# A change to a kernel

A Trainium2 kernel in raw Bass. Each change is traced through the code before it is run; then its result is given, and at the end why.

## The inputs

From the reference program:

~~~python
D_MODEL = 1024
BATCH = 1
SEQ = 1024
DEPTH = 1
CHUNK = 64
N_MIXERS = 3
N_HEADS = 16
HEAD_DIM = D_MODEL // N_HEADS
Q_BLOCK = 128
SG_CHUNK = 128
SG_WIDTH = D_MODEL
SG_GROUPS = 8
SG_GROUP_DIM = SG_WIDTH // SG_GROUPS
CONV_WIDTH = 31
D_FF = 4 * D_MODEL
N_A = (DEPTH + 2) // N_MIXERS
N_B = (DEPTH + 1) // N_MIXERS
N_C = DEPTH // N_MIXERS
EPS = 1e-6
D_MIX = D_MODEL
D_POOL = D_MIX // 4
POOL_WINDOWS = (2, 4, 8, 16)
N_POOL_GROUPS = len(POOL_WINDOWS)
POOL_GROUP = D_POOL // N_POOL_GROUPS
D_RWKV = D_MIX - D_POOL
HEAD_SIZE = 64
N_RWKV_HEADS = D_RWKV // HEAD_SIZE
D_DECAY_LORA = 64
D_AAA_LORA = 64
D_GATE_LORA = 128
D_RWKV_IN = 3 * D_RWKV + D_DECAY_LORA + D_AAA_LORA + D_GATE_LORA
D_IN = D_POOL + D_RWKV_IN
N_GROUPS = 4
EXPERTS_PER_GROUP = 8
N_EXPERTS = N_GROUPS * EXPERTS_PER_GROUP
TOP_K = 2
D_EXPERT = D_MODEL // 4
ROW_BLOCK = 128
LN_EPS = 1e-5
LNX_EPS = 64e-5
DEEPNORM_ALPHA = (2.0 * DEPTH) ** 0.25
DEEPNORM_BETA = (8.0 * DEPTH) ** -0.25
def setup_inputs(seed=0):
    out = dict(first_inputs(seed))
    for name, value in second_inputs(seed + 1).items():
        if name != "x":
            out[name + "_2"] = value
    return out
def setup_inputs(seed=0):
    import zlib
    import numpy as np
    out = dict(_drawn_inputs(seed))
    spreads = {}
    factors = {'norm_mix': 4.219,
     'fox_q_norm': 5.695,
     'fox_k_norm': 6.257,
     'a0_2': 4.622,
     'k_k_2': 23.644,
     'k_a_2': 3.193,
     'lnx_b_2': 28.92,
     'ln1_b_2': 3.768,
     'router_group_b_2': 4.998,
     'router_expert_b_2': 7.635,
     'ln2_b_2': 5.52,
     'w_up_2': 4.148,
     'lnx_g_2': 3.401}
    for name, (base, spread) in spreads.items():
        noise = np.random.default_rng([zlib.crc32(name.encode()), seed]).standard_normal(out[name].shape)
        drawn = base * np.exp(spread * noise) if base else spread * noise
        out[name] = __import__('jax').numpy.asarray(drawn.astype(out[name].dtype))
    for name, factor in factors.items():
        out[name] = (out[name] * factor).astype(out[name].dtype)
    return out
~~~

## The kernel

This version passes the check below. Parts that the changes do not touch are left out, as marked.

~~~python
from contextlib import ExitStack
import concourse.bass as bass
from concourse import mybir
F32 = mybir.dt.float32
BF16 = mybir.dt.bfloat16
I32 = mybir.dt.int32
U32 = mybir.dt.uint32
ALU = mybir.AluOpType
ACT = mybir.ActivationFunctionType
AX = mybir.AxisListType
P = 128
S = 1024
D = 1024
TT = S // P
KT = D // P
NB = 512
# ... lines 17 to 22 left out
class Scope:
    def __init__(self, nc, tag):
        self.nc, self.tag, self.stack = nc, tag, ExitStack()
# ... lines 26 to 30 left out
    def sb(self, name, shape, dt=F32):
        return self.stack.enter_context(self.nc.sbuf_tensor(f"{self.tag}_{name}", shape, dt))
    def ps(self, name, shape, dt=F32):
        return self.stack.enter_context(self.nc.psum_tensor(f"{self.tag}_{name}", shape, dt))
    def sem(self, name):
        handle = self.stack.enter_context(self.nc.semaphore(f"{self.tag}_{name}"))
        USED.append(handle)
        return handle
# ... lines 39 to 53 left out
    ident = scope.sb("ident", [P, P])
    ones = scope.sb("ones", [P, P])
    cumul = scope.sb("cumul", [P, P])
# ... lines 57 to 73 left out
        last = nc.tensor.matmul(pmod[:, m:m + 1], lhsT=acc[m // KT][:, (m % KT) * P:(m % KT + 1) * P],
                                rhs=ones[:, 0:1], start=True, stop=True)
# ... lines 76 to 117 left out
        ps = s.ps("ps", [P, 8, NB])
# ... lines 119 to 134 left out
        x_in = [s.sem(f"x_in{t}") for t in range(TT)]
# ... lines 136 to 138 left out
        xn_act, xn_dve, turned, taken_a, taken_v = (s.sem(n) for n in "xn_act xn_dve turned taken_a taken_v".split())
# ... lines 140 to 143 left out
        gain_in, mm, taken, part, squared, summed = (s.sem(n) for n in "gain_in mm taken part squared summed".split())
# ... lines 145 to 207 left out
                def turn(r):
                    half, c = r // KT, r % KT
                    if c == 0:
                        pe.wait_ge(xn_act, 2 * (half + 1))
                        pe.wait_ge(xn_dve, 2 * (half + 1))
                    if r >= TB:
                        pe.wait_ge(taken_v if r % 2 else taken_a, (r - TB) // 2 + 1)
                    for j in range(HT):
                        last = nc.tensor.transpose(ps[:, r % TB, j * P:(j + 1) * P], xn[:, half * HT + j, c * P:(c + 1) * P], ident[:])
                    last.then_inc(turned, 1)
# ... lines 218 to 541 left out
        logits = [s.sb("logits_long", [P, 2, S]), s.sb("logits_short", [P, 2, NB])]
# ... lines 543 to 551 left out
        turn = s.ps("turn", [P, 2, NB])
# ... lines 553 to 557 left out
        turned = [s.sem("turned0"), s.sem("turned1")]
# ... lines 559 to 838 left out
def finish_pass(nc, dve, C, gate, xres, t1, ended, base, copied):
    m1, m5, m6, m7, m2, m4, m3 = (C[:, i, :] for i in range(7))
    done = [0]
# ... lines 842 to 845 left out
    def row(c, t, n, from_step):
        cs = slice(n * NB, (n + 1) * NB)
        dve.wait_ge(ended, from_step)
        scaled = step(nc.vector.tensor_tensor(c, c, gate[:, cs], ALU.mult))
# ... lines 850 to 879 left out
def stage_out_mlp(nc, main, tail, early, w1, w2, w_head, xres, ada_acc, b_ada, cols, modc, gates, ones, ident):
# ... lines 881 to 885 left out
    with Scope(nc, "mlp") as s:
# ... lines 887 to 891 left out
        ps = s.ps("ps", [P, 8, NB])
        w1s = early.rearrange("p (n k c) -> p n k c", n=2, k=KT)
        hT = main[:, :, 2 * D:3 * D]
# ... lines 895 to 924 left out
        mm, gated, added = s.sem("mm"), s.sem("gated"), s.sem("added")
        out_taken, out_part, out_cols, out_tokens = (s.sem(n) for n in "out_taken out_part out_cols out_tokens".split())
        sq_done, var_ok, root, rstd_ok, xn_done, turned, h_taken = (
            s.sem(n) for n in "sq_done var_ok root rstd_ok xn_done turned h_taken".split())
        x_turned, x_taken, head_in = s.sem("x_turned"), s.sem("x_taken"), s.sem("head_in")
        w1_in = [s.sem(f"w1_in{n}") for n in range(2)]
        w2_in = [s.sem(f"w2_in{n}") for n in range(4)]
        up, down, taken, part, squared = s.sem("up"), s.sem("down"), s.sem("taken"), s.sem("part"), s.sem("squared")
# ... lines 933 to 987 left out
        with nc.Block() as block:
# ... lines 989 to 1031 left out
            def _(pe):
# ... lines 1033 to 1115 left out
                def down_product(g, j, name):
# ... lines 1117 to 1121 left out
                    T, S = down_sum[j % 2][0:3], down_sum[j % 2][3]
# ... lines 1123 to 1253 left out
            def _(dve):
                def sums_of(n):
                    A11, A12, A21, A22 = (w1s[:, n % 2, k0:k0 + HK, f * P:(f + 1) * P]
                                          for f, k0 in ((0, 0), (0, HK), (1, 0), (1, HK)))
                    S = [sums[n % 2][:, i, :].rearrange("p (k f) -> p k f", k=HK) for i in range(4)]
# ... lines 1259 to 1309 left out
                def down_sums(g, j, i, x):
                    at = FPAIRS * g + j
                    T, S = down_sum[j % 2][0:3], down_sum[j % 2][3]
# ... lines 1313 to 1463 left out
PAIRS = 6
# ... lines 1465 to 1467 left out
WIN = 64
# ... lines 1469 to 1476 left out
        self.sem, self.names = sem, names.split()
# ... lines 1478 to 1483 left out
        self.up = scope.sb("up", [P, 3, P])
# ... lines 1485 to 1488 left out
def stage_pool(nc, main, tail, early, head_cols, pool_w, inv_count, lora_in, gate, xres, y_dram, ident, pre, A):
    PAD = 16
    LORA, POOLED = (3, 2), (1, 0)
    GROUP_ORDER = LORA + POOLED
    with Scope(nc, "pool") as s:
# ... lines 1494 to 1497 left out
        ps = s.ps("ps", [P, 8, NB])
        ws = early.rearrange("p (n k c) -> p n k c", n=4, k=KT)
        xT = main[:, :, 2 * D:3 * D]
# ... lines 1501 to 1505 left out
        c_in, blank_ready, blanked, pre_in = s.sem("c_in"), s.sem("blank_ready"), s.sem("blanked"), s.sem("pre_in")
        mm, copied, cleared, ended = s.sem("mm"), s.sem("copied"), s.sem("cleared"), s.sem("ended")
        x_turned, x_taken, v, mapped, pooled, scaled, lora, bent = (
# ... lines 1509 to 1511 left out
        with nc.Block() as block:
# ... lines 1513 to 1595 left out
            def _(dve):
                step = [0]
                def done(ins):
                    step[0] += 1
                    ins.then_inc(v, 1)
                    dve.wait_ge(v, step[0])
# ... lines 1602 to 1608 left out
                def pool_sums(half, n):
                    hi = PAD + (half + 1) * NB
                    dve.wait_ge(copied, place(half, n) + 1)
                    src, dst, lag, start = z[:, n, :], acc[:, 0, :], 1, PAD + half * (NB - PAD)
                    for level in range(2 + 2 * n):
# ... lines 1614 to 1618 left out
                        else:
                            done(nc.vector.tensor_tensor(dst[:, lo:hi], src[:, lo:hi], src[:, lo - lag:hi - lag], ALU.add))
                            src, dst, lag = dst, acc[:, (level + 1) % 2, :], 2 * lag
# ... lines 1622 to 1643 left out
def stage_rwkv(nc, ps, main, tail, early, pre, w_rkv, lora_up, ln_rows, lora_in, w_mix, ident):
    UT = 2 * P
    UNITS = PAIRS * WPAIRS
    NW = UT // WIN
# ... lines 1648 to 1650 left out
    with Scope(nc, "rwkv") as s:
        ws, up, par_all, gains, cst, head_of, keep = pre.ws, pre.up, pre.par_all, pre.gains, pre.cst, pre.head_of, pre.keep
        xT, mixT = main[:, :, 2 * D:3 * D], main[:, :, 0:D]
# ... lines 1654 to 1686 left out
        stats = s.sb("stats", [P, 4, 6])
        mv = s.sb("mv", [P, 4, 2])
# ... lines 1689 to 1716 left out
        def rows(e):
# ... lines 1718 to 1738 left out
        with nc.Block() as block:
# ... lines 1740 to 2022 left out
            def _(act):
                def body(q, col, new_pair, prev, win, nxt):
# ... lines 2025 to 2028 left out
                    def copy(steps, dst, src):
                        nc.scalar.copy(dst, src).then_inc(steps.sem, 1)
# ... lines 2031 to 2133 left out
            def _(dve):
                tt, ts, stt = nc.vector.tensor_tensor, nc.vector.tensor_scalar, nc.vector.scalar_tensor_tensor
                copy, rec, put = nc.vector.tensor_copy, nc.vector.reciprocal, nc.vector.copy_predicated
# ... lines 2137 to 2285 left out
                ts(halves, par_all[:], 0.5, None, ALU.mult).then_inc(cleared, 1)
                ts(rest_ka, par_all[:], -0.5, 1.0, ALU.mult, ALU.add).then_inc(cleared, 1)
                tt(rk_all, head_of[:].unsqueeze(1).to_broadcast([P, UNITS, 2]),
                   par_all[:].rearrange("p (u n) -> p u n", n=NPAR)[:, :, R_K:R_K + 1].to_broadcast([P, UNITS, 2]),
                   ALU.mult).then_inc(cleared, 1)
# ... lines 2291 to 2305 stand in the diff
EXPERTS = GROUPS * PER_GROUP
D_EXP = D // 4
LOGITS = GROUPS + EXPERTS
# ... lines 2309 to 2311 left out
ROWS = BLOCKS * P
FAR = 1e30
# ... lines 2314 to 2320 stand in the diff
        self.tok = scope.sb("tok", [P, TT])
        self.row = scope.sb("row", [P, 6, EXPERTS])
# ... lines 2323 to 2327 left out
        self.ei = scope.sb("ei", [P, 2, TT])
        self.pos = scope.sb("pos", [P, 2, TT])
# ... lines 2330 to 2336 stand in the diff
    row, oh, ei, pos = routing.row, routing.oh, routing.ei, routing.pos
    with Scope(nc, "mixr") as s:
        stats = s.sb("stats", [P, 2, 6])
# ... lines 2340 to 2345 stand in the diff
        g4 = s.sb("g4", [P, 3, GROUPS])
        em = s.sb("em", [P, EXPERTS])
        e32 = s.sb("e32", [P, EXPERTS])
        both = s.sb("both", [P, TT, EXPERTS])
# ... lines 2350 to 2353 left out
        c_in, g_in = s.sem("c_in"), s.sem("g_in")
        mm, mm_taken, v, root_ready, rooted, h_ready, h_out = (s.sem(n) for n in
                                                               "mm mm_taken vector_step root_ready rooted h_ready h_out".split())
        turned, taken, logit, lg_taken, both_ready, counted, pos_taken, total = (
            s.sem(n) for n in "turned taken logit lg_taken both_ready counted pos_taken total".split())
# ... lines 2359 to 2364 stand in the diff
            @block.sync
            def _(sp):
# ... lines 2367 to 2374 stand in the diff
                    sp.dma_start(h_dram[t * P:(t + 1) * P, :], hres[:, t, :]).then_inc(h_out, 16)
                sp.wait_ge(h_out, 16 * TT)
                sp.wait_ge(g_in, 32 * AHEAD)
            @block.tensor
            def _(pe):
                def mix(t, n, ks):
                    for k in ks:
                        last = nc.tensor.matmul(ps[:, 2 * (t % 2) + n, :], lhsT=mixT[:, k, t * P:(t + 1) * P], rhs=ws[:, k, n * NB:(n + 1) * NB],
# ... lines 2383 to 2401 stand in the diff
                    pe.wait_ge(both_ready, t + 1)
                    if t:
                        pe.wait_ge(pos_taken, 2 * t)
                    out = ps[:, 7, t * EXPERTS:(t + 1) * EXPERTS]
                    last = nc.tensor.matmul(out, lhsT=cumul[:], rhs=both[:, t, :], start=True, stop=(t == 0))
                    if t:
                        last = nc.tensor.matmul(out, lhsT=ones[:], rhs=sums[:, t, :], start=False, stop=True)
                    if t == TT - 1:
                        last = nc.tensor.matmul(ps[:, 7, TT * EXPERTS:(TT + 1) * EXPERTS], lhsT=ones[:], rhs=sums[:, TT, :],
                                                start=True, stop=True)
                    last.then_inc(counted, 1)
                def first_rows(t):
                    pe.wait_ge(slotted, t + 1)
                    if t >= TT - 2:
                        pe.wait_ge(taken, 2 * TT)
                    for c in range(2):
# ... lines 2418 to 2444 stand in the diff
                    last = nc.tensor.matmul(ps[:, 5, a * EXPERTS:(a + 1) * EXPERTS], lhsT=routing.lane[:, a, :], rhs=acc[:],
# ... lines 2446 to 2448 left out
            def _(act):
                def take(t):
                    act.wait_ge(turned, t + 1)
# ... lines 2452 to 2456 left out
                for t in range(TT):
                    if t:
                        take(t - 1)
                    act.wait_ge(root_ready, t + 1)
                    nc.scalar.activation(mv[:, 2:3], mv[:, 2:3], ACT.Sqrt).then_inc(rooted, 1)
                take(TT - 1)
                act.wait_ge(exp_in, 2)
# ... lines 2464 to 2469 stand in the diff
            @block.vector
            def _(dve):
                step = [0]
                tt, ts, stt, red, ttr = (nc.vector.tensor_tensor, nc.vector.tensor_scalar, nc.vector.scalar_tensor_tensor,
                                         nc.vector.tensor_reduce, nc.vector.tensor_tensor_reduce)
                def done(ins):
                    step[0] += 1
                    ins.then_inc(v, 1)
                    dve.wait_ge(v, step[0])
                def normalise(t):
                    b = 2 * (t % 2)
                    h = hres[:, t, :]
                    dve.wait_ge(mm, t + 1)
# ... lines 2483 to 2489 stand in the diff
                    done(ts(scratch, vals, best, 1000.0, ALU.is_lt, ALU.mult))
                    done(ttr(out=scratch, in0=scratch, in1=iota, scale=1.0, scalar=3e38, op0=ALU.add, op1=ALU.min, accum_out=index))
                    done(ts(onehot, iota, index, None, ALU.is_equal))
                iota_g, iota_e, iota_p = cnt[:, IG:IG + GROUPS], cnt[:, IE:IE + EXPERTS], cnt[:, IOTA:IOTA + P]
                def route(t):
                    dve.wait_ge(logit, t + 1)
                    tt(lg[:, t, :], ps[:, 6, 40 * t:40 * t + LOGITS], br[:], ALU.add).then_inc(lg_taken, 1)
                    dve.wait_ge(lg_taken, t + 1)
                    gl, el = lg[:, t, 0:GROUPS], lg[:, t, GROUPS:]
                    first_max(gl, iota_g, g4[:, 0, :], top[:, t, 0:1], top[:, t, 3:4], g4[:, 1, :])
                    done(ts(gx[:, t, :], gl, top[:, t, 0:1], None, ALU.subtract))
                    by_group = em[:].rearrange("p (g e) -> p g e", g=GROUPS)
                    done(tt(by_group, el.rearrange("p (g e) -> p g e", g=GROUPS),
                            g4[:, 1, :].unsqueeze(2).to_broadcast([P, GROUPS, PER_GROUP]), ALU.mult))
                    done(ts(g4[:, 2, :], g4[:, 1, :], -1.0, FAR, ALU.add, ALU.mult))
                    done(tt(by_group, by_group, g4[:, 2, :].unsqueeze(2).to_broadcast([P, GROUPS, PER_GROUP]), ALU.add))
                    first_max(em[:], iota_e, e32[:], top[:, t, 1:2], ei[:, 0, t:t + 1], oh[:, 0, t, :])
                    done(stt(out=em[:], in0=oh[:, 0, t, :], scalar=-3.0 * FAR, in1=em[:], op0=ALU.mult, op1=ALU.add))
                    first_max(em[:], iota_e, e32[:], top[:, t, 2:3], ei[:, 1, t:t + 1], oh[:, 1, t, :])
                    done(tt(both[:, t, :], oh[:, 0, t, :], oh[:, 1, t, :], ALU.add))
                    tt(sums[:, t + 1, :], sums[:, t, :], both[:, t, :], ALU.add).then_inc(both_ready, 1)
                    done(tt(toh[:, :, t, :], oh[:, :, t, :], tok[:, t:t + 1].unsqueeze(2).to_broadcast([P, 2, EXPERTS]), ALU.mult))
                def find_slot(t):
                    dve.wait_ge(both_ready, TT if t == TT - 1 else t + 1)
                    dve.wait_ge(counted, t + 1)
                    if 0 < t < TT - 1:
                        dve.wait_ge(found, t)
                        if t == 1:
# ... lines 2518 to 2523 stand in the diff
                        dve.wait_ge(pos_taken, 2 * t + c + 1)
                    if t >= 2:
                        dve.wait_ge(found, t - 1)
                    for c in range(2):
                        ts(slot[:, c, t % 2, :], iota_p, pos[:, c, t:t + 1], None, ALU.is_equal).then_inc(slotted_half, 1)
                    dve.wait_ge(slotted_half, 2 * t + 2)
                    dve.sem_inc(slotted, 1)
# ... lines 2531 to 2533 left out
                done(nc.vector.memset(row[:, 2, :], 1.0))
# ... lines 2535 to 2554 stand in the diff
                dve.wait_ge(rows_spread, 1)
# ... lines 2556 to 2562 stand in the diff
    with Scope(nc, "ex") as s:
        QD = D // 4
        idx = s.sb("idx", [P, NW, 4], I32)
        xT = s.sb("xT", [P, 2, D])
        sil = s.sb("sil", [P, 2, D_EXP])
        hid = s.sb("hid", [P, 2, D_EXP])
        hT = s.sb("hT", [P, 2, 2, P])
        y = s.sb("y", [P, 2, D])
        yg = room.rearrange("p (r c) d -> p r c d", c=2)
        mv = s.sb("mv", [P, TT, 4])
# ... lines 2573 to 2579 left out
        cnt, row, blk, soft, gx, in_more, ob = (routing.cnt, routing.row, routing.blk, routing.soft, routing.gx, routing.in_more, routing.ob)
        ps = s.ps("ps", [P, 2 * RING, NB])
        plist, pg, ph, py = (ps[:, 2 * n:2 * n + 2, :] for n in range(4))
# ... lines 2583 to 2585 left out
        pipe, more = Ring(), Ring()
        for ring, tag in ((pipe, "p"), (more, "o")):
# ... lines 2588 to 2590 left out
        x_in = [s.sem(f"x_in{n}") for n in range(NW)]
# ... lines 2592 to 2598 left out
        r_in, g_in = s.sem("r_in"), [s.sem(f"g_in{n}") for n in range(RING)]
        weighed, scaled, summed, added, centre, squared, rooted, inverse, shifted, ready, stored = (s.sem(n) for n in (
# ... lines 2601 to 2606 left out
        with nc.Block() as block:
            @block.sync
            def _(sp):
                def load(b, n):
                    sp.dma_start(gu[n], w_gu[b]).then_inc(w_in[n], 16)
                    sp.dma_start(dn[n], w_d[b]).then_inc(w_in[n], 16)
# ... lines 2613 to 2615 left out
                    sp.dma_start(y_rows[b], y[:, n % 2, :]).then_inc(y_out[n % 2], 16)
                for n in range(2):
# ... lines 2618 to 2624 stand in the diff
                    for n in range(NW):
                        store(NW * j + n, n)
# ... lines 2627 to 2643 left out
                for t in range(TT):
                    sp.wait_ge(ready, t + 1)
                    sp.dma_start(out_rows[t * P:(t + 1) * P, :], hres[:, t, :]).then_inc(stored, 16)
                sp.wait_ge(stored, 16 * TT)
            @block.gpsimd
            def _(pool):
                def gather(b, n, index):
                    nc.gpsimd.tensor_copy(idx[:, n, :].unsqueeze(2), tok_of_row[:, :, index]).then_inc(idx_ready, 1)
                    pool.wait_ge(idx_ready, b - NW + 1)
                    pool.sem_inc(gate, 1)
                    for a in range(4):
# ... lines 2655 to 2661 stand in the diff
                                                     ).then_inc(x_in[n], 16)
                pool.wait_ge(place_known, 1)
                for n in range(2 * TT):
                    nc.gpsimd.tensor_scalar(place_of[:, n, :], cnt[:, IOTA:IOTA + P], routing.place[:, n // TT, n % TT:n % TT + 1], None,
                                            ALU.is_equal).then_inc(placed, 1)
                with pool.Fori(1, EXPERTS // NW) as j:
                    for n in range(NW):
                        pool.wait_ge(pipe.x_turned, NW * j + n - NW + 1)
# ... lines 2670 to 2689 left out
                pool.sem_inc(gate, 1)
                pool.wait_ge(dest_known, 1)
                for t in range(TT):
                    if t >= RING:
                        pool.wait_ge(summed, t - RING + 1)
                    for c in range(2):
                        nc.gpsimd.indirect_dma_start(out=yg[:, t % RING, c, :], out_offset=None, in_=y_dram,
                                                     in_offset=bass.IndirectOffsetOnAxis(ap=dest[:, c, t:t + 1], axis=0)
# ... lines 2698 to 2706 stand in the diff
                def turn_h(ring, b, n):
                    for j in range(2):
                        last = nc.tensor.transpose(ph[:, n % 2, j * P:(j + 1) * P], hid[:, n % 2, j * P:(j + 1) * P], ident[:])
                    last.then_inc(ring.h_turned, 1)
# ... lines 2711 to 2716 left out
                FIRST, REST = range(0, 5), range(5, KT)
                def p_up_first(b, n, turn):
                    pe.wait_ge(w_in[n], 32 * turn)
                    pe.wait_ge(pipe.x_turned, b + 1)
                    pe.wait_ge(pipe.hidden, b + 1)
                    up(pipe, b, n, FIRST)
# ... lines 2723 to 2731 left out
                def weigh_rows(t):
# ... lines 2733 to 2735 left out
                    for half in range(2):
                        for c in range(2):
                            last = nc.tensor.matmul(ps[:, 2 * (t % RING) + half, :], lhsT=diag[:, c, t, :],
                                                    rhs=yg[:, t % RING, c, half * NB:(half + 1) * NB], start=(c == 0), stop=(c == 1))
                    last.then_inc(summed, 1)
                pe.sem_inc(pipe.gated, 2)
# ... lines 2742 to 2749 stand in the diff
                        p_up_first(b + 1, (n + 1) % NW, j + 1 + (n + 1) // NW)
                        p_turn_h(b, n)
                        up(pipe, b + 1, (n + 1) % NW, REST)
# ... lines 2753 to 2788 left out
            def _(act):
# ... lines 2790 to 2793 left out
                def p_silu(b, n):
                    act.wait_ge(pipe.gated, b + 3)
                    act.wait_ge(pipe.hidden, b + 1)
                    silu(pipe, b, n)
                def p_take_y(b, n, turn):
                    act.wait_ge(pipe.downed, b + 3)
                    act.wait_ge(y_out[n % 2], 16 * turn)
                    take_y(pipe, b, n)
# ... lines 2802 to 2808 stand in the diff
                        p_silu(b + 1, n + 1)
                        p_take_y(b, n, 2 * j + n // 2 + 1)
# ... lines 2811 to 2823 left out
                for t in range(TT):
# ... lines 2825 to 2827 left out
                    nc.scalar.activation(xT[:, t % 2, :], hres[:, t, :], ACT.Square, bias=mv[:, t, 1:2],
                                         accum_out=mv[:, t, 2:3]).then_inc(squared, 1)
                    act.wait_ge(squared, t + 1)
                    nc.scalar.activation(mv[:, t, 3:4], mv[:, t, 2:3], ACT.Sqrt, bias=eps[:], scale=1.0 / D).then_inc(rooted, 1)
            @block.vector
            def _(dve):
                def turn_x(ring, n):
                    nc.vector.transpose(xT[:, n % 2, :].rearrange("p (k t j) -> p t k j", k=KT, t=4),
                                        xg[:, n, :].rearrange("p (t k j) -> p t k j", t=4, k=KT)).then_inc(ring.x_turned, 1)
                def p_turn_x(b, n, turn):
                    dve.wait_ge(x_in[n], 64 * turn)
                    dve.wait_ge(pipe.gated, b + 1)
                    turn_x(pipe, n)
                def hidden(ring, b, n):
                    nc.vector.tensor_tensor(hid[:, n % 2, :], pg[:, n % 2, D_EXP:], sil[:, n % 2, :], ALU.mult
                                            ).then_inc(ring.hidden, 1)
                def take_h(ring, b, n):
                    nc.vector.tensor_copy(hT[:, n % 2, :, :].rearrange("p a b -> p (a b)"), ph[:, n % 2, 0:2 * P]
                                          ).then_inc(ring.h_taken, 1)
                def take_y(ring, b, n):
                    nc.vector.tensor_copy(y[:, n % 2, 0:NB], py[:, 0, :]).then_inc(ring.y_taken_v, 1)
                def p_hidden(b, n):
                    dve.wait_ge(pipe.silu, b + 1)
                    dve.wait_ge(pipe.h_turned, b + 1)
                    hidden(pipe, b, n)
# ... lines 2853 to 2868 left out
                def done(ins):
                    steps[0] += 1
                    ins.then_inc(late, 1)
                    dve.wait_ge(late, steps[0])
# ... lines 2873 to 2878 stand in the diff
                        limits.unsqueeze(1).to_broadcast([P, EXPERTS, MAX_MORE]), ALU.is_gt))
                done(red(row[:, 1, :], more_of, AX.X, ALU.add))
                done(nc.vector.tensor_tensor_scan(row[:, 3, :], row[:, 2, :], row[:, 1, :], 0.0, ALU.mult, ALU.add))
                done(tt(row[:, 4, :], row[:, 3, :], row[:, 1, :], ALU.subtract))
# ... lines 2883 to 2894 left out
                done(ts(blk[:, 1], turns[:], 0.5, None, ALU.is_gt))
                done(tt(blk[:, 0], blk[:, 0], blk[:, 1], ALU.mult))
                done(tt(blk[:, 2], blk[:, 0], ei[:], ALU.add))
# ... lines 2898 to 2904 stand in the diff
                done(red(ob[:, 0:OVERFLOW], ble, AX.X, ALU.add))
                done(ts(ob[:, 0:OVERFLOW], ob[:, 0:OVERFLOW], float(EXPERTS - 1), None, ALU.min))
                done(nc.vector.tensor_copy(ob[:, OVERFLOW:], row[:, 3, EXPERTS - 1:]))
                nc.vector.tensor_copy(over[:], ob[0:1, :]).then_inc(over_known, 1)
# ... lines 2909 to 2921 left out
                for t in range(TT):
                    for c in range(2):
                        nc.vector.tensor_scalar(diag[:, c, t, :], ident[:], wgt[:, c, t:t + 1], None, ALU.mult).then_inc(weighed, 1)
                nc.vector.memset(eps[:], LN_EPS).then_inc(scaled, 1)
                dve.sem_inc(pipe.h_taken, 2)
                dve.sem_inc(pipe.y_taken_v, 1)
# ... lines 2928 to 2934 stand in the diff
                        p_turn_x(b + 2, (n + 2) % NW, j + 1 + (n + 2) // NW)
                        p_take_h(b, n)
                        p_hidden(b + 1, n + 1)
# ... lines 2938 to 2982 left out
def first_program(nc, A, scope, xres, f_rows, consts):
    ident, ones, cumul = consts
    main = scope.sb("main", [P, TT, QKV])
# ... lines 2986 to 2992 left out
    with Scope(nc, "h1") as h:
        hT = h.sb("hT", [P, KT, S])
# ... lines 2995 to 2997 left out
    tail = scope.sb("tail", [P, 7 * NB])
# ... lines 2999 to 3003 left out
def second_program(nc, A, scope, main, tail, early, gates, norm, xres, h_dram, y_dram, out_rows, consts):
    ident, ones, cumul = consts
    with Scope(nc, "mixing") as x:
        with Scope(nc, "pre") as p:
            pre = Early(p, norm.rearrange("p t h -> p (t h)")[:, 0:PAIRS * WPAIRS * NPAR])
            stage_pool(nc, main, tail, early, A["head_cols"], A["pool_w"], A["inv_count"], gates, gates[:, 1, :], xres, y_dram, ident, pre, A)
            ps = x.ps("ps", [P, 8, NB])
            stage_rwkv(nc, ps, main, tail, early, pre, A["w_rkv"], A["lora_up"], A["ln1"], gates, A["w_mix"], ident)
        dest = scope.sb("dest", [P, 2, TT], I32)
        wgt = scope.sb("wgt", [P, 2, TT])
# ... lines 3014 to 3026 stand in the diff
def chunks(w, n):
    k, m = w.shape
    return w.reshape(k // P, P, m // n, n).transpose(2, 1, 0, 3)
def layouts_second(np, I):
# ... lines 3031 to 3046 left out
    up = np.zeros((PAIRS, P, 3, P), np.float32)
# ... lines 3048 to 3054 left out
    src, dst = a[:, None] % WIN, a[None, :WIN]
# ... lines 3056 to 3062 left out
    keep = np.broadcast_to((t[:2 * P] % WIN != 0).astype(np.float32), (P, 2 * P))
    return {
        "w_head": chunks(head, P).transpose(1, 0, 2, 3), "head_cols": head_cols, "pool_w": pool_w, "inv_count": inv_count,
# ... lines 3066 to 3075 stand in the diff
        "b_router": np.concatenate([I["router_group_b_2"][0], I["router_expert_b_2"][0]]),
# ... lines 3077 to 3082 stand in the diff
    wi = I["fox_w_in"][0]
    return {
        "x": I["x"][0],
# ... lines 3086 to 3096 left out
def kernel(**inputs):
# ... lines 3098 to 3100 left out
    I = {k: np.asarray(v) for k, v in inputs.items()}
    L = {**layouts_first(np, I), **layouts_second(np, I), **layouts_third(np, I)}
    nc = _bacc.Bacc("TRN2", target_bir_lowering=False, num_devices=1)
    arrays, A = {}, {}
    for name, a in L.items():
        a = np.ascontiguousarray(a)
        arrays[f"in_{name}"] = a
        A[name] = nc.dram_tensor(f"in_{name}", a.shape, mybir.dt.from_np(a.dtype), kind="ExternalInput").ap()
    out = nc.dram_tensor("out_0", (1, S, D), F32, kind="ExternalOutput").ap()
    h_rows = nc.dram_tensor("h_rows", (S, D), F32, kind="Internal").ap()
    f_rows = nc.dram_tensor("f_rows", (HEADS, S), F32, kind="Internal").ap()
    y_rows = nc.dram_tensor("y_rows", (ROWS, D), F32, kind="Internal").ap()
    USED.clear()
    with Scope(nc, "all") as g:
        consts = constants(nc, g)
        xres = g.sb("xres", [P, TT, D])
        main, tail, early, gates, norm = first_program(nc, A, g, xres, f_rows, consts)
# ... lines 3118 to 3121 left out
~~~

## The check

Each version is built for the chip and then run in the instruction-level simulator with its race detector on. The run must end, and the outputs must be finite and agree with the reference within bounds. A version can fail by a data race, a semaphore race, a deadlock, NaN or inf, wrong values, a read of memory that it has not written, or a refusal by the build. The simulator fills memory that was never written with NaN and refuses most reads of bytes that still belong to an earlier tile. The race detector takes semaphore waits and drains, with what follows from them, as order. Queue order serves between TensorE's matmuls and transposes, except in the row-tile case below; on another engine it does not order a compute instruction's write after an earlier compute instruction's read, whatever the distance. It also counts as data races, when nothing orders them, two engines on one PSUM bank and 32-partition quadrant, reads included; two matmuls from different row tiles of one tiling mode into one bank and quadrant; and two Pool instructions in which different Q7 cores both read or both write the same 16 partitions, the cores being counted from each operand's start partition. A wait on an engine's compute instruction covers its earlier compute instructions. Most reads of SBUF or PSUM bytes last written under another tensor's name are refused, padding included.

## Change 1, to the kernel above

~~~diff
--- before.py
+++ after.py
@@ -2291,15 +2291,16 @@
                 dve.wait_ge(cleared, 5)
                 each_unit(dve, body)
                 dve.wait_ge(dve_y.sem, dve_y.at(UNITS - 1, "y_out"))
-def layer_norm_steps(nc, dve, src, stats, mv, g_row, b_row, n, done, root_ready, rooted):
+def layer_norm_steps(nc, dve, src, plain, stats, mv, g_row, b_row, n, done, root_ready, rooted, plain_ready):
     for c in range(2):
         done(nc.vector.bn_stats(stats[:, c, :], src[:, c * NB:(c + 1) * NB]))
     done(nc.vector.bn_aggr(mv[:, 0:2], stats[:].rearrange("p a b -> p (a b)")))
     nc.vector.tensor_scalar(mv[:, 2:3], mv[:, 1:2], LN_EPS, None, ALU.add).then_inc(root_ready, 1)
     dve.wait_ge(rooted, n + 1)
     done(nc.vector.reciprocal(mv[:, 2:3], mv[:, 2:3]))
-    done(nc.vector.tensor_scalar(src, src, mv[:, 0:1], mv[:, 2:3], ALU.subtract, ALU.mult))
-    done(nc.vector.tensor_tensor(src, src, g_row, ALU.mult))
+    nc.vector.tensor_scalar(plain, src, mv[:, 0:1], mv[:, 2:3], ALU.subtract, ALU.mult).then_inc(plain_ready, 1)
+    dve.wait_ge(plain_ready, n + 1)
+    done(nc.vector.tensor_tensor(src, plain, g_row, ALU.mult))
     done(nc.vector.tensor_tensor(src, src, b_row, ALU.add))
 GROUPS = 4
 PER_GROUP = 8
@@ -2314,7 +2315,7 @@
 IOTA = GROUPS + EXPERTS + OVERFLOW + MAX_MORE
 class Routing:
     def __init__(self, scope, lane):
-        self.cnt = scope.sb("cnt", [P, IOTA + P])
+        self.cnt = scope.sb("cnt", [P, IOTA + P + 1])
         self.top = scope.sb("top", [P, TT, 4])
         self.gx = scope.sb("gx", [P, TT, GROUPS])
         self.soft = scope.sb("soft", [P, 4, TT])
@@ -2330,7 +2331,7 @@
         self.quarter = scope.sb("quarter", [P, 1])
         self.lane = lane
 def stage_mix_route(nc, ps, mixT, ws, rows, hres, h_dram, w_router, b_router, counts_in, tok_of_row, routing, w_gu, w_d, gu, dn,
-                    ones, cumul, ident):
+                    w_gu_first, ln_cols, plain, first_slots, first_x, ones, cumul, ident):
     IG, IE, IB, IJ = 0, GROUPS, GROUPS + EXPERTS, GROUPS + EXPERTS + OVERFLOW
     AHEAD = 2
     cnt, top, gx, soft, tok = routing.cnt, routing.top, routing.gx, routing.soft, routing.tok
@@ -2340,6 +2341,9 @@
         mv = s.sb("mv", [P, 3])
         hT = s.sb("hT", [P, 2, KT, P])
         wr = s.sb("wr", [P, KT, LOGITS])
+        wg = s.sb("wg", [P, KT, LOGITS])
+        wb = s.sb("wb", [P, KT, LOGITS])
+        lc = s.sb("lc", [P, 2, KT])
         br = s.sb("br", [P, LOGITS])
         lg = s.sb("lg", [P, TT, LOGITS])
         own = s.sb("own", [P, TT])
@@ -2359,6 +2363,8 @@
         exp_in, exps, slotted, found, tok_ready = (s.sem(n) for n in "exp_in exps slotted found tok_ready".split())
         rows_known, slotted_half, rows_spread = s.sem("rows_known"), s.sem("slotted_half"), s.sem("rows_spread")
         acc = s.sb("acc", [P, EXPERTS])
+        plain_ready, folded, bias_sum, bias_ready = (s.sem(n) for n in "plain_ready folded bias_sum bias_ready".split())
+        picked, first_placed, first_turned = s.sem("picked"), s.sem("first_placed"), s.sem("first_turned")
         def rows_at(t):
             return ps[:, 4, 0:EXPERTS] if t >= TT - 2 else ps[:, 7, (TT + 1) * EXPERTS:(TT + 2) * EXPERTS]
         with nc.Block() as block:
@@ -2367,8 +2373,9 @@
                 sp.dma_start(wr[:], w_router).then_inc(c_in, 16)
                 sp.dma_start(br[:], b_router.partition_broadcast(P)).then_inc(c_in, 16)
                 sp.dma_start(cnt[:], counts_in.partition_broadcast(P)).then_inc(c_in, 16)
+                sp.dma_start(lc[:], ln_cols).then_inc(c_in, 16)
                 for n in range(AHEAD):
-                    sp.dma_start(gu[n], w_gu[n]).then_inc(g_in, 16)
+                    sp.dma_start(gu[n], w_gu[n] if n else w_gu_first).then_inc(g_in, 16)
                     sp.dma_start(dn[n], w_d[n]).then_inc(g_in, 16)
                 for t in range(TT):
                     sp.wait_ge(h_ready, t + 1)
@@ -2383,19 +2390,19 @@
                                                 start=(k == 0), stop=(k == KT - 1))
                     return last
                 def turn(t):
-                    pe.wait_ge(h_ready, t + 1)
+                    pe.wait_ge(plain_ready, t + 1)
                     if t:
                         pe.wait_ge(taken, 2 * t)
                     for k in range(KT):
                         last = nc.tensor.transpose(ps[:, 4 + k // 4, (k % 4) * P:(k % 4 + 1) * P],
-                                                   hres[:, t, k * P:(k + 1) * P], ident[:])
+                                                   plain[:, t % 2, k * P:(k + 1) * P], ident[:])
                     last.then_inc(turned, 1)
                 def logits(t):
                     pe.wait_ge(taken, 2 * t + 2)
                     if t:
                         pe.wait_ge(lg_taken, t)
                     for k in range(KT):
-                        last = nc.tensor.matmul(ps[:, 6, 40 * t:40 * t + LOGITS], lhsT=hT[:, t % 2, k, :], rhs=wr[:, k, :],
+                        last = nc.tensor.matmul(ps[:, 6, 40 * t:40 * t + LOGITS], lhsT=hT[:, t % 2, k, :], rhs=wg[:, k, :],
                                                 start=(k == 0), stop=(k == KT - 1))
                     last.then_inc(logit, 1)
                 def count(t):
@@ -2418,27 +2425,48 @@
                         last = nc.tensor.matmul(rows_at(t), lhsT=slot[:, c, t % 2, :], rhs=toh[:, c, t, :],
                                                 start=(c == 0 and t != TT - 1), stop=(c == 1 and t != TT - 2))
                     last.then_inc(found, 1)
+                def bias_row():
+                    pe.wait_ge(folded, 2)
+                    for k in range(KT):
+                        last = nc.tensor.matmul(ps[:, 7, 0:LOGITS], lhsT=ones[:], rhs=wb[:, k, :], start=(k == 0), stop=(k == KT - 1))
+                    last.then_inc(bias_sum, 1)
+                def pick(t):
+                    pe.wait_ge(h_ready, t + 1)
+                    pe.wait_ge(first_placed, t + 1)
+                    for k in range(KT):
+                        last = nc.tensor.matmul(ps[:, k // 4, (k % 4) * P:(k % 4 + 1) * P], lhsT=hres[:, t, k * P:(k + 1) * P],
+                                                rhs=first_slots[:, t, :], start=(t == 0 and k % 4 == 0), stop=(t == TT - 1 and k % 4 == 3))
+                    last.then_inc(picked, 1)
                 pe.sem_inc(mm, 1)
                 for t in range(1, TT):
                     if t >= 2:
                         pe.wait_ge(mm_taken, t - 1)
-                    mix(t, 0, range(KT))
-                    mix(t, 1, range(0, 4))
-                    turn(t - 1)
-                    mix(t, 1, range(4, KT)).then_inc(mm, 1)
-                    if t == 1:
-                        pe.wait_ge(c_in, 48)
-                    logits(t - 1)
-                    if t >= 3:
-                        first_rows(t - 3)
+                    mix(t, 0, range(0, 2))
                     if t >= 2:
                         count(t - 2)
+                    mix(t, 0, range(2, KT))
+                    if t == 1:
+                        bias_row()
+                    turn(t - 1)
+                    mix(t, 1, range(0, 2))
+                    logits(t - 1)
+                    mix(t, 1, range(2, 5))
+                    if t >= 2:
+                        first_rows(t - 2)
+                    mix(t, 1, range(5, KT)).then_inc(mm, 1)
+                count(TT - 2)
+                pe.wait_ge(mm_taken, TT - 1)
+                pick(0)
+                pick(1)
                 turn(TT - 1)
+                pick(2)
                 logits(TT - 1)
-                first_rows(TT - 3)
-                count(TT - 2)
+                pick(3)
+                first_rows(TT - 2)
+                for t in range(4, TT - 1):
+                    pick(t)
                 count(TT - 1)
-                first_rows(TT - 2)
+                pick(TT - 1)
                 first_rows(TT - 1)
                 pe.wait_ge(rows_known, 1)
                 for a in range(4):
@@ -2464,6 +2492,9 @@
                 nc.scalar.activation(gx[:], gx[:], ACT.Exp).then_inc(exps, 1)
                 nc.scalar.activation(soft[:, 0, :], soft[:, 0, :], ACT.Exp).then_inc(exps, 1)
                 act.wait_ge(exps, 2)
+                act.wait_ge(picked, TT)
+                nc.scalar.copy(first_x[:, 0:NB], ps[:, 0, :]).then_inc(first_turned, 1)
+                act.wait_ge(first_turned, 1)
             @block.gpsimd
             def _(pool):
                 nc.gpsimd.iota(toki[:], pattern=[[4 * P, TT]], base=0, channel_multiplier=4).then_inc(tok_ready, 1)
@@ -2483,7 +2514,10 @@
                     nc.vector.scalar_tensor_tensor(out=h, in0=h, scalar=ALPHA, in1=ps[:, b:b + 2, :].rearrange("p a b -> p (a b)"),
                                                    op0=ALU.mult, op1=ALU.add).then_inc(mm_taken, 1)
                     dve.wait_ge(mm_taken, t + 1)
-                    layer_norm_steps(nc, dve, h, stats, mv, rows[:, 0, :], rows[:, 1, :], t, done, root_ready, rooted)
+                    if t >= 2:
+                        dve.wait_ge(turned, t - 1)
+                    layer_norm_steps(nc, dve, h, plain[:, t % 2, :], stats, mv, rows[:, 0, :], rows[:, 1, :], t, done, root_ready, rooted,
+                                     plain_ready)
                     dve.sem_inc(h_ready, 1)
                 def first_max(vals, iota, scratch, best, index, onehot):
                     done(red(best, vals, AX.X, ALU.max))
@@ -2518,6 +2552,9 @@
                             done(nc.vector.tensor_copy(acc[:], rows_at(t - 1)))
                         else:
                             done(tt(acc[:], acc[:], rows_at(t - 1), ALU.add))
+                    ts(first_slots[:, t, :], cnt[:, IOTA + 1:IOTA + 1 + P], ps[:, 7, t * EXPERTS:t * EXPERTS + 1], both[:, t, 0:1],
+                       ALU.is_equal, ALU.mult).then_inc(first_placed, 1)
+                    dve.wait_ge(first_placed, t + 1)
                     for c in range(2):
                         ttr(out=e32[:], in0=oh[:, c, t, :], in1=ps[:, 7, t * EXPERTS:(t + 1) * EXPERTS], scale=1.0, scalar=-1.0,
                             op0=ALU.mult, op1=ALU.add, accum_out=pos[:, c, t:t + 1]).then_inc(pos_taken, 1)
@@ -2535,20 +2572,24 @@
                 for t in range(TT):
                     normalise(t)
                     if t == 0:
-                        dve.wait_ge(c_in, 48)
+                        dve.wait_ge(c_in, 64)
+                        tt(wb[:], wr[:], lc[:, 1, :].unsqueeze(2).to_broadcast([P, KT, LOGITS]), ALU.mult).then_inc(folded, 1)
+                        tt(wg[:], wr[:], lc[:, 0, :].unsqueeze(2).to_broadcast([P, KT, LOGITS]), ALU.mult).then_inc(folded, 1)
                         done(red(g4[:, 0, :], ident[:].rearrange("p (a j) -> p a j", a=4), AX.X, ALU.add))
                         done(ttr(out=g4[:, 1, :], in0=g4[:, 0, :], in1=iota_g, scale=1.0, scalar=0.0, op0=ALU.mult, op1=ALU.add,
                                  accum_out=routing.quarter[:]))
                         done(nc.vector.tensor_copy(routing.lane.rearrange("p a (b j) -> p a b j", b=4),
                                                    ident[:].rearrange("p (a j) -> p a j", a=4).unsqueeze(2).to_broadcast([P, 4, 4, P // 4])))
-                    if t:
-                        route(t - 1)
-                    if t >= 2:
-                        find_slot(t - 2)
-                route(TT - 1)
+                        dve.wait_ge(bias_sum, 1)
+                        tt(br[:], br[:], ps[:, 7, 0:LOGITS], ALU.add).then_inc(bias_ready, 1)
+                        dve.wait_ge(bias_ready, 1)
+                    else:
+                        find_slot(t - 1)
+                    route(t)
                 tt(soft[:, 0, :], top[:, :, 2], top[:, :, 1], ALU.subtract).then_inc(exp_in, 2)
-                find_slot(TT - 2)
                 find_slot(TT - 1)
+                dve.wait_ge(picked, TT)
+                nc.vector.tensor_copy(first_x[:, NB:D], ps[:, 1, :]).then_inc(first_turned, 1)
                 dve.wait_ge(found, TT)
                 tt(acc[:], acc[:], rows_at(TT - 1), ALU.add).then_inc(rows_known, 1)
                 done(nc.vector.tensor_copy(row[:, 0, :], ps[:, 7, TT * EXPERTS:(TT + 1) * EXPERTS]))
@@ -2556,7 +2597,8 @@
                 done(ts(tok_of_row[:, :, 0:EXPERTS], ps[:, 5, 0:4 * EXPERTS].rearrange("p (a e) -> p a e", a=4), routing.quarter[:],
                         None, ALU.add))
                 dve.wait_ge(exps, 2)
-def stage_experts_combine(nc, h_dram, w_gu, w_d, gu, dn, xg, over, tok_of_row, routing, y_dram, room, rows, diag, hres, dest, wgt, ln_rows,
+                dve.wait_ge(first_turned, 2)
+def stage_experts_combine(nc, h_dram, w_gu, w_d, gu, dn, xg, first_x, over, tok_of_row, routing, y_dram, room, rows, diag, hres, dest, wgt, ln_rows,
                           out_rows, ident):
     NW = 4
     RING = 4
@@ -2618,7 +2660,8 @@
                     sp.dma_start(rows[:, n, :], ln_rows[n].partition_broadcast(P)).then_inc(r_in, 16)
                 for n in range(2):
                     sp.sem_inc(w_in[n], 32)
-                    sp.wait_ge(x_in[n], 64)
+                sp.sem_inc(x_in[0], 64)
+                sp.wait_ge(x_in[1], 64)
                 for n in range(2, NW):
                     load(n, n)
                 with sp.Fori(0, EXPERTS // NW - 1) as j:
@@ -2655,7 +2698,7 @@
                         nc.gpsimd.indirect_dma_start(out=xg[:, n, a * QD:(a + 1) * QD], out_offset=None, in_=h_quarters,
                                                      in_offset=bass.IndirectOffsetOnAxis(ap=idx[:, n, a:a + 1], axis=0)
                                                      ).then_inc(x_in[n], 16)
-                for n in range(NW):
+                for n in range(1, NW):
                     for a in range(4):
                         nc.gpsimd.indirect_dma_start(out=xg[:, n, a * QD:(a + 1) * QD], out_offset=None, in_=h_quarters,
                                                      in_offset=bass.IndirectOffsetOnAxis(ap=tok_of_row[:, a, n:n + 1], axis=0)
@@ -2698,9 +2741,9 @@
                                                      ).then_inc(g_in[t % RING], 16)
             @block.tensor
             def _(pe):
-                def up(ring, b, n, ks):
+                def up(ring, b, n, ks, x=None):
                     for k in ks:
-                        last = nc.tensor.matmul(pg[:, n % 2, :], lhsT=xT[:, n % 2, k * P:(k + 1) * P], rhs=gu[n][:, k, :], start=(k == 0),
+                        last = nc.tensor.matmul(pg[:, n % 2, :], lhsT=(xT[:, n % 2, :] if x is None else x)[:, k * P:(k + 1) * P], rhs=gu[n][:, k, :], start=(k == 0),
                                                 stop=(k == KT - 1))
                     if ks[-1] == KT - 1:
                         last.then_inc(ring.gated, 1)
@@ -2742,8 +2785,7 @@
                 pe.sem_inc(pipe.h_turned, 2)
                 pe.sem_inc(pipe.downed, 2)
                 pe.sem_inc(more.downed, 1)
-                p_up_first(0, 0, 1)
-                up(pipe, 0, 0, REST)
+                up(pipe, 0, 0, range(KT), first_x)
                 with pe.Fori(0, EXPERTS // NW - 1) as j:
                     for n in range(NW):
                         b = NW * j + n
@@ -2802,7 +2844,8 @@
                 act.sem_inc(pipe.y_taken_a, 1)
                 for t in range(TT):
                     nc.scalar.activation(hres[:, t, :], hres[:, t, :], ACT.Identity, scale=ALPHA).then_inc(scaled, 1)
-                p_silu(0, 0)
+                    if t == 4:
+                        p_silu(0, 0)
                 with act.Fori(0, EXPERTS // NW - 1) as j:
                     for n in range(NW):
                         b = NW * j + n
@@ -2873,6 +2916,7 @@
                 tt, ts, red, stt = (nc.vector.tensor_tensor, nc.vector.tensor_scalar, nc.vector.tensor_reduce,
                                     nc.vector.scalar_tensor_tensor)
                 dve.sem_inc(pipe.hidden, 2)
+                dve.sem_inc(pipe.x_turned, 1)
                 dve.sem_inc(more.x_turned, 1)
                 limits = cnt[:, GROUPS + EXPERTS + OVERFLOW:GROUPS + EXPERTS + OVERFLOW + MAX_MORE]
                 done(tt(more_of, row[:, 0, :].unsqueeze(2).to_broadcast([P, EXPERTS, MAX_MORE]),
@@ -2898,7 +2942,7 @@
                 dve.wait_ge(place_known, 1)
                 done(stt(out=blk[:, 3], in0=blk[:, 2], scalar=float(P), in1=place[:], op0=ALU.mult, op1=ALU.add))
                 nc.vector.tensor_copy(dest[:], blk[:, 3]).then_inc(dest_known, 1)
-                p_turn_x(0, 0, 1)
+                p_hidden(0, 0)
                 p_turn_x(1, 1, 1)
                 done(tt(ble, row[:, 3, :].unsqueeze(1).to_broadcast([P, OVERFLOW, EXPERTS]),
                         cnt[:, GROUPS + EXPERTS:GROUPS + EXPERTS + OVERFLOW].unsqueeze(2).to_broadcast([P, OVERFLOW, EXPERTS]), ALU.is_le))
@@ -2928,7 +2972,6 @@
                 dve.sem_inc(y_out[0], 16)
                 dve.sem_inc(y_out[1], 16)
                 dve.sem_inc(o_stored, 1)
-                p_hidden(0, 0)
                 with dve.Fori(0, EXPERTS // NW - 1) as j:
                     for n in range(NW):
                         b = NW * j + n
@@ -3014,13 +3057,16 @@
         over = scope.sb("over", [1, OVERFLOW + 1], I32)
         tok_of_row = scope.sb("tok_of_row", [P, 4, BLOCKS], I32)
         routing = Routing(scope, tail[:, 2 * D:2 * D + 4 * P].rearrange("p (a q) -> p a q", a=4))
+        first_x = tail[:, 2 * D + 4 * P:3 * D + 4 * P]
         own = early.rearrange("p (n f d) -> p n f d", n=2, f=2)
         gu = [main[:, :, c:c + NB] for c in (2 * D, 2 * D + NB, D, D + NB)]
         dn = [own[:, 0], own[:, 1], main[:, 0:2, 0:D], main[:, 2:4, 0:D]]
         stage_mix_route(nc, ps, main[:, :, 0:D], main[:, :, D:2 * D], gates, xres, h_dram, A["w_router"], A["b_router"], A["counts"],
-                        tok_of_row, routing, A["w_gu"], A["w_d"], gu, dn, ones, cumul, ident)
+                        tok_of_row, routing, A["w_gu"], A["w_d"], gu, dn, A["w_gu_first"], A["ln1_cols"],
+                        tail[:, 0:2 * D].rearrange("p (n d) -> p n d", n=2), first_x.rearrange("p (t q) -> p t q", t=TT), first_x,
+                        ones, cumul, ident)
     diag = tail[:, 0:2 * D].rearrange("p (c t n) -> p c t n", c=2, t=TT)
-    stage_experts_combine(nc, h_dram, A["w_gu"], A["w_d"], gu, dn, main[:, 4:8, 0:D], over, tok_of_row, routing, y_dram,
+    stage_experts_combine(nc, h_dram, A["w_gu"], A["w_d"], gu, dn, main[:, 4:8, 0:D], first_x, over, tok_of_row, routing, y_dram,
                           main[:, :, 2 * D:3 * D], gates, diag, xres, dest, wgt, A["ln2"], out_rows, ident)
 def col(v):
     return v.reshape(-1, P).T
@@ -3066,10 +3112,12 @@
         "w_rkv": rkv, "lora_up": up, "unit_cols": unit_cols, "window_consts": cst, "head_consts": heads, "scan_keep": keep, "lnx_g": I["lnx_g_2"][0],
         "w_mix": chunks(I["w_out_2"][0], NB), "ln1": np.stack([I["ln1_g_2"][0], I["ln1_b_2"][0]]),
     }
+def chunk_rows(w):
+    return w.reshape(-1, P, w.shape[1]).transpose(1, 0, 2)
 def layouts_third(np, I):
     gu = np.concatenate([I["exp_gate_2"][0], I["exp_up_2"][0]], axis=2)
     counts = np.concatenate([np.arange(GROUPS), np.arange(EXPERTS), np.arange(OVERFLOW), P * np.arange(1, MAX_MORE + 1),
-                             np.arange(P)])
+                             np.arange(P + 1)])
     return {
         "w_router": np.concatenate([I["router_group_2"][0], I["router_expert_2"][0]], axis=1).reshape(KT, P, LOGITS)
         .transpose(1, 0, 2),
@@ -3077,6 +3125,8 @@
         "counts": counts.astype(np.float32),
         "w_gu": gu.reshape(EXPERTS, 4, KT, P // 4, 2 * D_EXP).transpose(0, 1, 3, 2, 4).reshape(EXPERTS, P, KT, 2 * D_EXP),
         "w_d": I["exp_down_2"][0].reshape(EXPERTS, 2, P, D).transpose(0, 2, 1, 3),
+        "w_gu_first": chunk_rows(gu[0]),
+        "ln1_cols": np.stack([col(I["ln1_g_2"][0]), col(I["ln1_b_2"][0])], axis=1),
         "ln2": np.stack([I["ln2_g_2"][0], I["ln2_b_2"][0]]),
     }
 def layouts_first(np, I):
~~~

### Trace

1. Hunks in order.
 - `layer_norm_steps`: the normalised row goes to `plain`, new semaphore `plain_ready`; `src` becomes `plain*g+b`.
 - `cnt` widened by one column; stage signature gains `w_gu_first, ln_cols, plain, first_slots, first_x`.
 - New SBUF `wg`, `wb`, `lc`; new semaphores `plain_ready folded bias_sum bias_ready picked first_placed first_turned`.
 - sync: loads `lc` (`c_in` to 64); `gu[0]` comes from `w_gu_first`.
 - PE: `turn` reads `plain`, `logits` uses `wg`, new `bias_row` (bank 7) and `pick` (banks 0, 1), reordered loop.
 - ACT and DVE: `first_x` halves copied from banks 0 and 1, `first_turned`; `first_slots` in `find_slot`; DVE loop reordered.
 - Experts: block 0 uses `first_x`; the slot 0 gather and first `p_turn_x` go; `x_in[0]` and `x_turned` are pre-incremented; `p_silu(0,0)` and `p_hidden(0,0)` move.
 - `tail` views and host layouts.

2. Space and ownership. `tail` is [P, 7*NB], 3584 floats. `plain` takes 0:2048, lane 2048:2560, `first_x` 2560:3584. The end `3D+4P` is exactly 3584. All remain under `tail`, so no name changes. `wg`, `wb`, `lc` add 1152+1152+64 bytes per partition; the total cannot be formed and the growth is small.

3. `plain` reuse. It has two slots. `if t >= 2: dve.wait_ge(turned, t - 1)`: at t=2 it waits for turned 1, i.e. `turn(0)` done reading slot 0; at t=7 it waits for 6, `turn(5)`, slot 1. `turn(t)` waits `plain_ready >= t+1`. The DVE write-to-read is covered by `dve.wait_ge(plain_ready, n + 1)`. Closed.

4. Router algebra. `plain` rows transposed give index k*128+p. `wg = wr*g` and `lc` from `col` have that same index. `bias_row` sums `wb` through `ones` over p and k, so each partition gets b@wr, added to `br` before `route(0)`. PE waits `folded >= 2` before `bias_row`, which precedes `logits(0)`, so `wg` is complete. `c_in` is 64 for four DMAs, waited in full. Closed.

5. Deadlock, first trips. PE t=1: mix(1,0) to bank 2, `bias_row` (folded 2, from DVE after `normalise(0)`), `turn(0)` (plain_ready 1), `logits(0)`, mm 2. DVE t=0 waits bias_sum 1 and then logit 1; neither needs mm 2. DVE t=1: `normalise(1)` on mm 2, `find_slot(0)` on counted 1. PE t=2: mm_taken 1, `count(0)` with both_ready 1, `turn(1)`, `logits(1)` (lg_taken 1), `first_rows(0)` (slotted 1), mm 3.
 Middle, DVE t=4: `find_slot(3)` needs found 3, from `first_rows(2)` in PE t=4, issued before mm 5; and counted 4, from PE t=5 whose mm_taken wait is 4. Satisfied.
 Last: `count(6)` needs both_ready 7 (`route(6)`, logit 7 from PE t=7) and pos_taken 12. mm_taken 7 is met by `normalise(6)`. `turn(7)` needs plain_ready 8, from mm 8. `find_slot(6)` has counted 7 and found 6. `first_rows(6)` needs slotted 7 and taken 16. `pick(4..6)` need first_placed at most 7. `count(7)` has both_ready 8 and pos_taken 14. `pick(7)` needs first_placed 8 from `find_slot(7)`. No cycle.

6. Bank 7 collisions. Does PE write it while DVE reads it? DVE reads after `counted t+1`. The next PE writes are `first_rows(t)`, behind `slotted t+1`, and `count(t+1)`, behind pos_taken 2t+2. The `first_slots` read precedes the pos reads and is waited through `first_placed`; the `acc` read is waited by `done`. `bias_row` is read before `bias_ready`, and `count(0)` waits both_ready, later on DVE. For t=6, 7 the rows go to bank 4, behind taken 16. Closed.

7. Banks 0 and 1. `mix(6)` last wrote them and `normalise(6)` last read them; `pe.wait_ge(mm_taken, TT - 1)` covers that. `normalise(7)` reads banks 2 and 3. In `pick`, start is set only at t=0, k=0 and k=4. The Trainium skill's PSUM page states that such a first matmul clears the bits of the whole bank, after which disjoint columns overwrite once and then accumulate. The sum is [d, slot], eight tiles added. Closed.

8. `first_slots` values. `ps[:,7,32t]` is the inclusive count for expert 0 (pos starts from -1.0), compared with 1..128 at `IOTA+1`; that needs the extra column, and `np.arange(P + 1)` fills it. The multiply by `both[:, t, 0:1]` drops tokens not routed there. The two scalars are [P,1] fp32, one in PSUM, which the skill's VectorE pages do not forbid. Unused slots become zero rows. Closed.

9. `first_x` overlays `first_slots`. Copies start only after `picked >= 8`, and those picks waited all placements. ACT reads bank 0 and DVE bank 1, different banks, disjoint destinations. The data is ordered.

10. `first_turned` itself. ACT: `nc.scalar.copy(first_x[:, 0:NB], ...).then_inc(first_turned, 1)` then `act.wait_ge(first_turned, 1)`. DVE: `nc.vector.tensor_copy(first_x[:, NB:D], ...).then_inc(first_turned, 1)`, and at the end `dve.wait_ge(first_turned, 2)`. Which increment meets ACT's wait for 1? Both copies are released by the same event, `picked >= 8`; no wait orders one before the other. If DVE's copy ends first, ACT's wait passes with its own copy unfinished; if ACT's ends first, its own meets it. So a wait for 1 can be met by either of two unordered increments. The final wait for 2 saves the data but does not make ACT's wait unambiguous. The contrast is `taken_a`/`taken_v` and `y_taken_a`/`y_taken_v`, kept per engine. This fits the check's semaphore race.

11. Other shared counts. `folded` is DVE only, waited at its total. `x_in[0]` gets 64 from sync and 64 from the block 4 gather; the first printed wait on it afterwards is `p_turn_x` at turn 2, 128, which needs all of both. `bias_ready`, `first_placed` and `plain_ready` have one engine each.

12. Experts. `pipe.x_turned` is 1 by `dve.sem_inc`, so `p_turn_x(1,1,1)` makes 2 and `p_up_first(1)` passes. `up(0)` raises gated to 3, `p_silu(0,0)` waits 3, and `p_hidden(0,0)` waits silu 1 and h_turned 1 (pre-incremented to 2). `gu[0]` was loaded in the earlier block, where sync waits g_in 64. Layout: `chunk_rows` gives row k*128+p, matching `first_x`. No cycle in the printed lines.

13. Weighing. Data order, values and progress close. What remains is ACT's `act.wait_ge(first_turned, 1)`, with competing ACT and DVE increments on every schedule that reaches the end of the stage. The forecast is a semaphore race there; the doubt is whether the detector objects when a later wait takes the full count.

Verdict before the run: it fails with a semaphore race (chance of passing: 30 in 100).

### Result

The version failed with a semaphore race.

~~~text
SemaphoreRace: Activation (I-27990) waits for semaphore $125 mixr_first_turned >= 1, which can be met by DVE (I-27978) (incremented it to 1) and also by Activation (I-27328) (incremented it to 2): on hardware the wait may pass after either.
~~~

## Trying a fix

Step 10 found it: ACT's copy, I-27328 (which took `mixr_first_turned` to 2), and DVE's copy, I-27978 (which took it to 1), are unordered, and either can meet I-27990's wait for 1. The wait must count both increments, 2, as DVE's final wait already does.

~~~diff
--- before.py
+++ after.py
@@ -2495,5 +2495,5 @@
                 act.wait_ge(picked, TT)
                 nc.scalar.copy(first_x[:, 0:NB], ps[:, 0, :]).then_inc(first_turned, 1)
-                act.wait_ge(first_turned, 1)
+                act.wait_ge(first_turned, 2)
             @block.gpsimd
             def _(pool):
~~~

The semaphore has two increments in all, so a wait for 2 on ACT needs both and no uncounted one remains. DVE's copy waits only for `picked` at TT and for DVE's own earlier work, never for ACT's last wait, so no cycle appears. No space or value changes. What remains is a fault in the experts stage that the first stop hid, likely in the moved waits on `x_in[0]` or in left-out lines. Chance of passing: 85 in 100.

The patched version stopped with an error in the simulator.

~~~text
RuntimeError: Attempt to update semaphore #102 ex_x_in0 in software dma but it must start at 0 and instead its value is 64
~~~

### A second try, on top of the first

The first try's race is gone; a fault it hid now shows. Semaphore #102, `ex_x_in0`, is raised to 64 by `sp.sem_inc(x_in[0], 64)`, a line of the change standing in for the dropped slot 0 gather. The first software DMA on it is then the gather of block 4, and finds 64. The Trainium skill's DMA page asks for 0 at first DMA use. Without the stand-in, slot 0 counts 64 per gather starting at block 4. `p_turn_x` must then ask for one turn less on slot 0: block 4 has turn 2 and needs 64; block 28 has turn 8 and needs 448, from seven gathers. Restoring the gather would also start at 0, but undo the saving. The other printed `sem_inc` calls on DMA semaphores, on `w_in` and `y_out`, serve sync's DMAs, not software ones.

~~~diff
--- before.py
+++ after.py
@@ -2661,5 +2661,4 @@
                 for n in range(2):
                     sp.sem_inc(w_in[n], 32)
-                sp.sem_inc(x_in[0], 64)
                 sp.wait_ge(x_in[1], 64)
                 for n in range(2, NW):
@@ -2879,5 +2878,5 @@
                                         xg[:, n, :].rearrange("p (t k j) -> p t k j", t=4, k=KT)).then_inc(ring.x_turned, 1)
                 def p_turn_x(b, n, turn):
-                    dve.wait_ge(x_in[n], 64 * turn)
+                    dve.wait_ge(x_in[n], 64 * (turn if n else turn - 1))
                     dve.wait_ge(pipe.gated, b + 1)
                     turn_x(pipe, n)
~~~

`x_in[0]` stays 0 until Pool's gather of block 4, whose four DMAs bring the 64 that the turn of block 4 now awaits. The gather of block 8 waits for `x_turned` at 5, which that turn supplies, so counts stay separate. Slots 1 to 3 keep theirs. The risk is a left-out wait on `x_in[0]` that counts the old total of 512, which would now hang, or another fault that the early stop hid. Chance of passing: 77 in 100.

The patched version passed the check.

The pass confirms that ACT's wait for 2 and slot 0's shifted count satisfy the check together; the patched version was not run on a chip. Both faults are cured. The drop of the slot 0 gather stays. ACT now also waits for DVE's copy, which a semaphore per engine would spare. The left-out wait that the forecast feared caused no failure.

## Why change 1 failed

Two rules decide the case. The first is the message's: a wait for part of a count is ambiguous when an increment that it does not count can also meet it and is ordered neither after the wait nor after the increments that it does count. Both copies are released by `picked` reaching `TT`, and nothing orders one after the other. Before the change neither copy nor `first_turned` existed.

The second is the simulator's, and the Trainium skill's page on DMA gives it too: a semaphore that software DMAs raise must be 0 at its first DMA use. Before the change Pool's own gather was the first to raise `x_in[0]`, so it started at 0.

On a chip the early pass is real, but in the printed code DVE still waits `first_turned` for 2, the full total, before its part of the stage ends. Whether PE could read the left half early depends on how the block ends, which is not printed, so harm is unclear (not run).

The trace in hindsight. Step 10 decided the first run. Step 11 accepted `x_in[0]` because the first printed wait on it needs 128. That arithmetic holds, 64 from sync and 4 times 16 from the gather, but it tests only the total: the second run stopped because the count was already 64 when the first software DMA came to it. Step 12 followed the new order of the first blocks and did not ask this either. The first result settles step 13's doubt: the later wait for the full count does not excuse the earlier wait for 1. Its finding that ACT's wait was all that remained did not hold. The patched version passes with the other accesses of the change left as they were.

To carry over. When a copy is split between two engines that increment one semaphore, check every wait below the full total: if either unordered increment can meet it, the check reports a semaphore race even when a later wait takes the whole count. When a software DMA is dropped, do not replace its increment with a `sem_inc` ahead of the semaphore's first software DMA, which must find 0: lower the waits instead.
